# A change to a kernel

A Trainium2 kernel in raw Bass. Each change is traced through the code before it is run; then its result is given, and at the end why.

## The inputs

From the reference program:

~~~python
D_MODEL = 1024
BATCH = 1
SEQ = 256
DEPTH = 2
CHUNK = 64
Q_BLOCK = 128
N_A_LAYERS = DEPTH // 2
N_B_LAYERS = DEPTH - N_A_LAYERS
SSM_GROUP = 16
SSM_GROUPS = D_MODEL // SSM_GROUP
SSM_STATE = 64
DT_MIN = 0.001
DT_MAX = 0.1
N_HEADS = 16
QK_NOPE_DIM = 64
QK_ROPE_DIM = 32
V_HEAD_DIM = 64
Q_LORA_RANK = 256
KV_LORA_RANK = 256
ROPE_THETA = 10000.0
ATTN_SCALE = 1.0 / math.sqrt(QK_NOPE_DIM + QK_ROPE_DIM)
D_FF = ((8 * D_MODEL + 3 * 256 - 1) // (3 * 256)) * 256
EPS = 1e-6
DEPTH_2 = 1
N_META = 16
BLOCK_Q = 128
META_PAD = BLOCK_Q - N_META
ATTN_HEADS = 8
HEAD_DIM = 64
ATTN_WIDTH = ATTN_HEADS * HEAD_DIM
CONV_GROUPS = 8
CONV_WIDTH = 512
CONV_K = 3
D_FF_2 = 2816
NORM_EPS = 1e-6
IN_SPLITS = (ATTN_WIDTH, ATTN_WIDTH, ATTN_WIDTH, ATTN_HEADS,
             CONV_WIDTH, CONV_WIDTH, CONV_WIDTH, D_MODEL, D_MODEL)
IN_COLS = ATTN_WIDTH * 3 + ATTN_HEADS + CONV_WIDTH * 3 + D_MODEL * 2
_drawn_inputs = setup_inputs
def setup_inputs(seed=0):
    out = dict(first_inputs(seed))
    for name, value in second_inputs(seed + 1).items():
        if name != "x":
            out[name + "_2"] = value
    return out
def setup_inputs(seed=0):
    import zlib
    import numpy as np
    out = dict(_drawn_inputs(seed))
    spreads = {}
    factors = {'norm1_g': 8.0,
     'norm2_g': 4.294,
     's5_lam_re': 200.0,
     's5_log_dt': 2.708,
     's5_b_re': 3.537,
     's5_b_im': 3.44,
     's5_c_re': 3.438,
     's5_c_im': 3.49,
     's5_b_glu': 8.0,
     'kv_ada_b': 6.524,
     'kv_norm_g': 8.0,
     'kv_a_norm_g': 8.0,
     'k_nope_norm_g': 8.0,
     'k_rope_norm_g': 8.0,
     'mla_q_norm_g': 8.0,
     'mla_q_nope_norm_g': 8.0,
     'mla_q_rope_norm_g': 8.0,
     'b_forget_2': 95.088,
     'g_ffn2_post_2': 16.714,
     'meta_tokens_2': 6.545,
     'g_ffn1_pre_2': 8.0,
     'g_ffn1_post_2': 8.0,
     'g_mix_pre_2': 4.634,
     'g_mix_post_2': 7.512,
     'g_ffn2_pre_2': 3.071}
    for name, (base, spread) in spreads.items():
        noise = np.random.default_rng([zlib.crc32(name.encode()), seed]).standard_normal(out[name].shape)
        drawn = base * np.exp(spread * noise) if base else spread * noise
        out[name] = __import__('jax').numpy.asarray(drawn.astype(out[name].dtype))
    for name, factor in factors.items():
        out[name] = (out[name] * factor).astype(out[name].dtype)
    return out
~~~

## The kernel

This version passes the check below. Parts that the changes do not touch are left out, as marked.

~~~python
import math
import numpy as np
import concourse.bass as bass
from concourse import mybir
from contextlib import ExitStack
D = 1024
SEQ = 256
NMETA = 16
TALL = SEQ + NMETA
F = 2816
P = 128
KT = D // P
FT = F // P
EPS = 1e-6
HEADS1, NOPE, ROPE, VDIM = 16, 64, 32, 64
QK1 = NOPE + ROPE
HEADS2, DH2 = 8, 64
GROUPS, GCH, NST = 64, 16, 64
PAIRS = GROUPS // 2
CW = 512
SCALE1 = 1.0 / math.sqrt(QK1)
SCALE2 = DH2 ** -0.5
QT2 = ((128, 128), (128, 256), (16, 272))
NEG = -1e30
MAGIC = 1.5 * 2.0 ** 23
MAGIC14 = 1.5 * 2.0 ** 9
TWO_PI = 2.0 * math.pi
# ... lines 28 to 30 left out
PI_IN = 3.1415925
SLOTS = 4
SLOTF = KT * 288
DOWN_K = (0, 6, 12, 17, 22)
C_ID, C_ONE1024, C_ONE256, C_BLK, C_ROT, C_TRI, C_MASK, C_T = 0, 128, 256, 384, 512, 640, 768, 1152
C_INV, C_EPS, C_HPI, C_ONE, C_SEL, C_MAGIC, C_END = 1408, 1409, 1410, 1411, 1412, 1413, 1414
# ... lines 37 to 60 left out
VROWS = [("ada_b", 96), ("kv_ada_b", 16), ("norm1_g", 16), ("norm2_g", 16), ("s5_d", 8), ("s5_b_glu", 8),
         ("kv_norm_g", 8), ("kv_a_norm_g", 2), ("mla_q_norm_g", 2), ("g_ffn1_pre_2", 8), ("g_ffn1_post_2", 8),
         ("g_mix_pre_2", 8), ("g_mix_post_2", 8), ("g_ffn2_pre_2", 8), ("g_ffn2_post_2", 8), ("conv_w_2", 12)]
VAT, _n = {}, 0
for _name, _rows in VROWS:
    VAT[_name] = _n
# ... lines 67 to 69 left out
def build(nc, A, out):
    fp32, i32, f32r = mybir.dt.float32, mybir.dt.int32, mybir.dt.float32r
    ALU, ACT, AX = mybir.AluOpType, mybir.ActivationFunctionType, mybir.AxisListType
    MUL, ADD, SUB = ALU.mult, ALU.add, ALU.subtract
    ctx = ExitStack()
    with ctx:
        def sb(name, shape, dt=fp32):
            return ctx.enter_context(nc.sbuf_tensor(name, shape, dt))
        def sem(name):
            return ctx.enter_context(nc.semaphore(name))
        X = sb("X", [P, KT, TALL])
        SQ = sb("SQ", [P, KT, TALL])
        CN = sb("CN", [P, C_END])
        VEC = sb("VEC", [P, 256])
        VROW = sb("VROW", [P, 2, P])
        MOD = sb("MOD", [P, 112])
        GS = sb("GS", [P, 5, KT])
        GH = sb("GH", [P, 3, KT])
        STD = sb("STD", [P, 512])
        RSTD = sb("RSTD", [P, TALL])
        SG = sb("SG", [P, 2, 2, TALL])
        CROW = sb("CROW", [KT, P])
        CACT = sb("CACT", [P, KT])
        SMALL = sb("SMALL", [P, 64])
        BF = sb("BF", [HEADS2, 1])
        with nc.sbuf_tensor("H", [P, KT, TALL], fp32) as H:
            pass
        HH = sb("HH", [P, KT, TALL], f32r)
        with nc.sbuf_tensor("RING", [P, SLOTS, SLOTF], fp32) as RING:
            pass
        WL = sb("WL", [P, SLOTS, SLOTF], f32r)
        with nc.sbuf_tensor("ARENA", [P, 33000], fp32) as ARENA:
            pass
        PARTS = sb("PARTS", [P, 33000], f32r)
        PS = ctx.enter_context(nc.psum_tensor("PS", [P, 8, 512], fp32))
        def arena(at, *shape, area=ARENA):
            n = 1
            for s in shape:
                n *= s
            v = area[:, at:at + n]
            if len(shape) == 2:
                v = v.rearrange("p (a b) -> p a b", b=shape[1])
            if len(shape) == 3:
                v = v.rearrange("p (a b c) -> p a b c", b=shape[1], c=shape[2])
            return v, at + n
        WH, at = arena(0, SLOTS, KT * 256, area=PARTS)
        S5_AT = at
        HL, at = arena(at, KT, TALL, area=PARTS)
        LAYER_AT = at
        TAB, at = arena(S5_AT, 6, 4, SEQ)
        COS, SIN = TAB[:, 0:3, :, :], TAB[:, 3:6, :, :]
        BT, at = arena(at, 2, KT, P)
        CT, at = arena(at, 3, KT, P)
        LAM, at = arena(at, 6, PAIRS)
        ROWS, at = arena(at, 2, 512)
        WORK = at
        PC2, at = arena(at, 8, 2, SEQ)
        PS2, at = arena(at, 8, 2, SEQ)
        ZC, at = arena(at, 4, 2, SEQ)
        ZS, at = arena(at, 4, 2, SEQ)
        assert at <= 33000
        BRAW, at = arena(WORK, 2, PAIRS, GCH)
        BD, at = arena(at, 2, PAIRS, 32)
        CRAW, at = arena(at, 2, KT, P)
        LROW, at = arena(at, 16, P)
        BTMP, at = arena(at, 2, PAIRS, GCH)
        assert at <= 33000
        XIN = SQ[:, :, :].rearrange("p a b -> p (a b)")[:, 0:2 * D].rearrange("p (a b) -> p a b", b=D)
        QH, at = arena(LAYER_AT, HEADS1, SEQ)
        KH, at = arena(at, HEADS1, SEQ)
        VT, at = arena(at, 2, HEADS1 * VDIM)
        HK, at = arena(at, KT, SEQ)
        OAH, _ = arena(at - KT * SEQ, KT, SEQ, area=PARTS)
        OAL, at = arena(at, KT, SEQ, area=PARTS)
        CKV, at = arena(at, 2, SEQ)
        QA, at = arena(at, 2, SEQ)
        KR, at = arena(at, 3, SEQ)
        COSQ, at = arena(at, SEQ)
        SINQ, at = arena(at, SEQ)
        SQH, at = arena(at, 2, 2 * SEQ)
        SDH, at = arena(at, 2, 2 * SEQ)
        ROT, at = arena(at, 2 * SEQ)
        SM1, at = arena(at, 2, 3 * P)
        PT1, at = arena(at, 2, 3 * P)
        POSF, at = arena(at, 2, SEQ)
        assert at <= 33000
        POSI, at = arena(at, SEQ)
        POSI = POSI.bitcast(i32)
        YB, at = arena(LAYER_AT, KT, TALL)
        MIX_AT = at
        HIDH, at = arena(at, FT, TALL, area=PARTS)
        HIDL, at = arena(at, FT, TALL, area=PARTS)
        assert at <= 33000
        HIDHP, HIDLP = (h.rearrange("p (j two) t -> p j two t", two=2) for h in (HIDH, HIDL))
        at = MIX_AT
        Q2, at = arena(at, 4, TALL)
        K2, at = arena(at, 4, TALL)
        V2, at = arena(at, 3, HEADS2 * DH2)
        CB, at = arena(at, 4, TALL)
        CC, at = arena(at, 4, TALL)
        CU, at = arena(at, 4, TALL + 2)
        GAT, at = arena(at, 2 * KT, TALL)
        FROW, at = arena(at, 6, TALL)
        FQ, at = arena(at, 3, HEADS2)
        O2, at = arena(at, 4, TALL)
        FB, at = arena(at, HEADS2, TALL)
        SM2, at = arena(at, 2, 3, TALL)
        PT2, at = arena(at, 2, 432)
# ... lines 178 to 182 left out
        rot = CN[:, C_ROT:C_ROT + P]
        eps, hpi, one = CN[:, C_EPS:C_EPS + 1], CN[:, C_HPI:C_HPI + 1], CN[:, C_ONE:C_ONE + 1]
        def vec(name, m):
            return VEC[:, VAT[name] + m:VAT[name] + m + 1]
        def w_view(name, *lead):
            w = A[name]
            for l in lead:
                w = w[l]
            return w.rearrange("(k p) c -> p k c", p=P)
        UNITS = []
        AT = {}
        def stream(label, view, kts, c0, c1, width):
            AT[label] = len(UNITS)
            for c in range(c0, c1, width):
                UNITS.append((view[:, kts[0]:kts[1], c:min(c + width, c1)], kts[1] - kts[0], min(width, c1 - c)))
        def stream_ffn(label, gate, g0, up, u0, down):
            AT[label] = len(UNITS)
            UNITS.extend([("ffn", label, None)] * (FT + 16))
            SPLIT.extend(range(AT[label], len(UNITS)))
            FFN[label] = (gate, g0, up, u0, down)
        FFN = {}
        SPLIT = []
# ... lines 205 to 233 left out
        SPLIT_AT = {_u: _n for _n, _u in enumerate(SPLIT)}
        def down_unit(d):
            return (DOWN_K[d % 4 + 1] - DOWN_K[d % 4]) * 256
        def width(u):
            _, a, b = UNITS[u]
            if _ != "ffn":
                return a * b
            d = u - AT[a] - 2 * (FT // 2)
            return KT * 256 if d < 0 else down_unit(d)
        def parts(u, kts, cols):
            return [w[:, u % SLOTS, 0:kts * cols].rearrange("p (k c) -> p k c", c=cols) for w in (WH, WL)]
        def slot(u, kts, cols):
            return RING[:, u % SLOTS, 0:kts * cols].rearrange("p (k c) -> p k c", c=cols)
        w_loaded = [sem(f"w_loaded{s}") for s in range(SLOTS)]
        names = """unit_done rope_used const_loaded x_loaded meta_loaded vrow_zero vrow_loaded c_loaded s5_loaded b_loaded cm_loaded pos_loaded bf_loaded
            tr_ready tr_used lam_ready lam_used bt_ready bt_used ct_ready ct_used bd_ready bd_zero cact_ready cexp_ready lrow_dve lrow_act
            b_terms scan_ready zc_ready zs_ready meta_used row_copied ada_cols turn_raw turn_sin turn_cos xt_ready res_ready norm_sq norm_stat norm_std norm_scaled h_ready
            ada_used bu_ready bu_used prod_ready v_ready z_ready y_ready ysum_ready gelu_ready sig_ready
            silu_ready hid_ready kv_sq kv_stat kv_std kv_norm kr_rot kr_done hp_proj hp_sq hp_stat hp_std hp_scaled hp_rot hp_done
            v_copied hk_scaled hk_ready s_ready s_sb smax_ready exp_ready prob_ready pt_ready pt_copied o_ready o_copied
            rope_sin rope_ang meta_ready qk_copied v2_copied f_act f_dve f_ready fb_ready fq_ready fb_copied fq_copied
            gelu_hi w_hi w_lo norm_hi hid_hi hid_lo o_hi mix_sum mix_hi s2_ready s2_sb s2_max s2_exp s2_prob pt2_ready pt2_copied o2_ready o2_copied
            c_copied u_ready conv_ready gate_ready ya_ready mix_ready mix_part out_tr out_copied stored
            dve_step act_step pool_step""".split()
        S = {n: sem(n) for n in names}
        R_INIT, R_GLU, R_FFN0, R_WO, R_FFN1, R_Y2, R_X2, R_YM, R_XM, R_Y3, R_X3 = range(11)
        NORM_IN = [R_INIT, R_GLU, R_FFN0, R_WO, R_FFN1, R_Y2, R_X2, R_YM, R_XM, R_Y3]
        STAT_BANK = [0, 4, 0, 6, 0, 0, 0, 4, 4, 0]
        N_TOK = [SEQ] * 4 + [TALL] * 6
        FFNS = ["ffn0", "ffn1", "ffn2", "ffn3"]
        FFN_H = [1, 3, 4, 6]
        FFN_OUT = [R_FFN0, R_FFN1, R_Y2, R_Y3]
        MT = FT // 2
        ADA_SHIFT1, ADA_SCALE1, ADA_GATE1, ADA_SHIFT2, ADA_SCALE2, ADA_GATE2 = range(0, 48, 8)
        KV_SHIFT, KV_SCALE = 96, 104
        SCALED = {0: 0, 1: 1, 2: 2, 3: 3, 4: 4, 6: 5, 8: 6}
        IN_PARTS = {1: 0, 3: 1, 4: 2, 6: 3, 8: 4}
        ADA_FIRST = 8
        def ada_in(kt):
            a, b = ADA_FIRST + 5 * kt // 2, ADA_FIRST + 5 * (kt + 1) // 2
            return list(range(a, b))
        assert ada_in(KT - 1)[-1] == 27 and ada_in(0)[0] == ADA_FIRST
        def x_of(n):
            if n in (5, 7, 9):
                return YB
            return X[:, :, TALL - N_TOK[n]:TALL]
        T_ONE = CN[:, C_T:C_T + SEQ]
        block = ctx.enter_context(nc.Block())
        @block.sync
        def _(sp):
            def take(u, dst, src, iteration=None, per=4):
                if u >= SLOTS:
                    sp.wait_ge(S["unit_done"], u - SLOTS + 1 if iteration is None
                               else iteration * per + (u - SLOTS + 1))
                sp.dma_start(dst, src).then_inc(w_loaded[u % SLOTS], 16)
            u = 0
            while u < len(UNITS):
# ... lines 291 to 297 left out
                def pair(j, q, i):
                    take(u + 2 * q, slot(u + 2 * q, KT, 256), gate[:, :, j + g0, :], i)
                    take(u + 2 * q + 1, slot(u + 2 * q + 1, KT, 256), up[:, :, j + up0, :], i)
# ... lines 301 to 340 left out
            def turned(kt):
                pc, ps = PC2[:, 4 * (kt % 2):4 * (kt % 2) + 4], PS2[:, 4 * (kt % 2):4 * (kt % 2) + 4]
                pool.wait_ge(S["prod_ready"], 2 * kt + 2)
                nc.gpsimd.tensor_tensor(pc[:, :, 0, :], pc[:, :, 0, :], ps[:, :, 1, :], ADD)
                nc.gpsimd.tensor_tensor(pc[:, :, 1, :], pc[:, :, 1, :], ps[:, :, 0, :], SUB).then_inc(S["v_ready"], 1)
# ... lines 346 to 355 left out
        def _(act):
            steps = [0]
            def link(ins):
                steps[0] += 1
                ins.then_inc(S["act_step"], 1)
                act.wait_ge(S["act_step"], steps[0])
            def squares(n, label=None):
                x, T = x_of(n), N_TOK[n]
                for m in range(KT):
                    if label is not None and m == KT - 2:
                        w_highs(label, 0, 1)
                    act.wait_ge(S["res_ready"], KT * NORM_IN[n] + m + 1)
                    nc.scalar.activation(SQ[:, m, 0:T], x[:, m, :], ACT.Square).then_inc(S["norm_sq"], 1)
            def std(n):
                T = N_TOK[n]
                act.wait_ge(S["norm_stat"], n + 1)
                link(nc.scalar.activation(STD[:, 0:T], PS[:, STAT_BANK[n], 0:T], ACT.Ln, bias=eps))
                nc.scalar.activation(RSTD[:, 0:T], STD[:, 0:T], ACT.Exp, scale=-0.5).then_inc(S["norm_std"], 1)
            def shift(n, col):
                for m in range(KT):
                    act.wait_ge(S["norm_scaled"], KT * SCALED[n] + m + 1)
                    nc.scalar.activation(H[:, m, 0:SEQ], H[:, m, 0:SEQ], ACT.Identity,
                                         bias=MOD[:, col + m:col + m + 1]).then_inc(S["h_ready"], 1)
            def high(n, col=None):
                T = N_TOK[n]
                for m in range(KT):
                    act.wait_ge(S["norm_scaled"], KT * SCALED[n] + m + 1)
                    if col is None:
                        ins = nc.scalar.copy(HH[:, m, 0:T], SQ[:, m, 0:T])
                    else:
                        ins = nc.scalar.activation(HH[:, m, 0:T], SQ[:, m, 0:T], ACT.Identity,
                                                   bias=MOD[:, col + m:col + m + 1])
                    ins.then_inc(S["norm_hi"], 1)
            def w_high(u, i=None, at=None):
                n = 16 * (u // SLOTS + 1)
                act.wait_ge(w_loaded[u % SLOTS], n if i is None else i * 16 + n)
                w = width(u if at is None else at)
                nc.scalar.copy(WH[:, u % SLOTS, 0:w], RING[:, u % SLOTS, 0:w]).then_inc(S["w_hi"], 1)
            def w_highs(label, *which):
                for n in which:
                    w_high(AT[label] + n)
            def silu_ffn(f):
                T, u0, base = (SEQ if f < 2 else TALL), AT[FFNS[f]], MT * f
                def pair(j, p, q, i=None):
                    act.wait_ge(S["unit_done"], j * 2 + (u0 + 2))
                    if not (isinstance(j, int) and j < 2):
                        act.wait_ge(S["hid_lo"], j + (base - 1))
                    nc.scalar.activation(SG[:, p, :, 0:T], PS[:, 4 * p:4 * p + 2, 0:T], ACT.Silu)\
                        .then_inc(S["silu_ready"], 1)
                    w_high(u0 + 2 * q + 4, i)
                    act.wait_ge(S["hid_ready"], j + (base + 1))
                    nc.scalar.copy(HIDHP[:, j, :, 0:T], SG[:, p, :, 0:T]).then_inc(S["hid_hi"], 1)
                    w_high(u0 + 2 * q + 5, i)
# ... lines 409 to 449 left out
            def row_copy(s):
                act.wait_ge(S["unit_done"], 2 * s + 2)
                if s >= 2:
                    act.wait_ge(S["ada_cols"], s - 1)
                nc.scalar.copy(ROWS[:, s % 2, :], PS[:, 4 + 2 * (s % 2), :]).then_inc(S["row_copied"], 1)
            def turn_raw(kt):
                if kt >= 3:
                    act.wait_ge(S["zs_ready"], kt - 2)
                    act.wait_ge(S["zc_ready"], kt - 2)
                m = SIN[:, kt % 3, :, :]
                for q in range(4):
                    ins = nc.scalar.activation(m[:, q, :], T_ONE, ACT.Identity, scale=LAM[:, 1, 4 * kt + q:4 * kt + q + 1],
                                               bias=CN[:, C_MAGIC:C_MAGIC + 1])
                ins.then_inc(S["turn_raw"], 1)
            def table(kt):
                act.wait_ge(S["turn_cos"], kt + 1)
                k = kt % 3
                nc.scalar.activation(SIN[:, k, :, :], COS[:, k, :, :], ACT.Sin, scale=2 * PI_IN)
                link(nc.scalar.activation(COS[:, k, :, :], COS[:, k, :, :], ACT.Abs))
                nc.scalar.activation(COS[:, k, :, :], COS[:, k, :, :], ACT.Sin, scale=-TWO_PI, bias=hpi)\
                    .then_inc(S["turn_sin"], 1)
# ... lines 471 to 497 left out
            for c in range(4):
                act.wait_ge(S["unit_done"], AT["glu"] + c + 1)
                if c >= 2:
                    act.wait_ge(S["res_ready"], KT * R_GLU + 2 * (c - 1))
                for half in range(2):
                    nc.scalar.activation(SG[:, c % 2, half, 0:SEQ], PS[:, 2 * (c % 2) + half, 0:SEQ], ACT.Sigmoid,
                                         bias=vec("s5_b_glu", 2 * c + half)).then_inc(S["sig_ready"], 1)
                if c < 2:
                    w_highs("ffn0", c)
# ... lines 507 to 512 left out
            std(2)
            act.dma_start(POSI[NOPE:QK1, :], A["positions"].broadcast_to([ROPE, SEQ])).then_inc(S["pos_loaded"], 16)
            act.wait_ge(S["rope_ang"], 1)
            nc.scalar.activation(SINQ[NOPE:QK1, :], POSF[NOPE:QK1, 0, :], ACT.Sin)
# ... lines 517 to 522 left out
            shift(2, 48 + ADA_SHIFT1)
            act.wait_ge(S["unit_done"], AT["kva"] + 1)
            for b in range(3):
                rows = P if b < 2 else QK1
                nc.scalar.activation(SQ[0:rows, b, 0:SEQ], PS[0:rows, b, 0:SEQ], ACT.Square).then_inc(S["kv_sq"], 1)
            act.wait_ge(S["unit_done"], AT["dq"] + 1)
            for b in range(3, 5):
                nc.scalar.activation(SQ[:, b, 0:SEQ], PS[:, b, 0:SEQ], ACT.Square).then_inc(S["kv_sq"], 1)
            act.wait_ge(S["kv_stat"], 1)
            nc.scalar.activation(STD[:, :], PS[:, 5, :], ACT.Ln, bias=eps)
            link(nc.scalar.activation(SDH[0:QK1, 0, 0:SEQ], PS[0:QK1, 6, 0:SEQ], ACT.Ln, bias=eps[0:QK1]))
            nc.scalar.activation(STD[:, :], STD[:, :], ACT.Exp, scale=-0.5).then_inc(S["kv_std"], 1)
            nc.scalar.activation(SDH[0:QK1, 0, 0:SEQ], SDH[0:QK1, 0, 0:SEQ], ACT.Exp, scale=-0.5).then_inc(S["kv_std"], 1)
            for s in range(17):
                if s < 16:
                    rows = NOPE if s < 8 else QK1
                    if s in (11, 15):
                        act.wait_ge(S["unit_done"], AT["uq"] + (s - 7) // 4)
                    else:
                        act.wait_ge(S["hp_proj"], s + 1 if s < 11 else s)
                    if s >= 2:
                        act.wait_ge(S["hp_stat"], s - 1)
                    nc.scalar.activation(SQH[0:rows, s % 2, :], PS[0:rows, s % 2, :], ACT.Square).then_inc(S["hp_sq"], 1)
                if s in (4, 8):
                    c = s // 4 - 1
                    act.wait_ge(S["unit_done"], AT["kvb"] + c + 1)
                    for tt in range(2):
                        nc.scalar.copy(VT[:, tt, c * 512:(c + 1) * 512], PS[:, 6 + tt, :]).then_inc(S["v_copied"], 1)
                if s >= 1:
                    s1 = s - 1
                    rows = NOPE if s1 < 8 else QK1
                    act.wait_ge(S["hp_stat"], s1 + 1)
                    if s1 >= 2:
                        act.wait_ge(S["hp_scaled"], s1 - 1)
                    if s1 == 0:
                        act.wait_ge(S["kv_norm"], 1)
                    sd = SDH[0:rows, s1 % 2, :]
                    link(nc.scalar.activation(sd, PS[0:rows, 2 + s1 % 2, :], ACT.Ln, bias=eps[0:rows]))
                    nc.scalar.activation(sd, sd, ACT.Exp, scale=-0.5).then_inc(S["hp_std"], 1)
            for h in range(HEADS1 + 2):
                if h < HEADS1:
                    act.wait_ge(S["smax_ready"], h + 1)
                    q, k = SM1[:, h % 2, 0:P], SM1[:, h % 2, P:3 * P]
                    b = 4 * (h % 2)
                    nc.scalar.activation(q, q, ACT.Exp, bias=SMALL[:, b:b + 1], accum_out=SMALL[:, b + 2:b + 3])
                    nc.scalar.activation(k, k, ACT.Exp, bias=SMALL[:, b + 1:b + 2], accum_out=SMALL[:, b + 3:b + 4])\
                        .then_inc(S["exp_ready"], 1)
                if 1 <= h <= HEADS1:
# ... lines 571 to 598 left out
            for i, (dst, label) in enumerate(((Q2, "q2"), (Q2, "q2"), (K2, "k2"), (K2, "k2"))):
                c = i % 2
                act.wait_ge(S["unit_done"], AT[label] + c + 1)
                nc.scalar.activation(dst[:, 2 * c:2 * c + 2, :], PS[:, 2 * i:2 * i + 2, 0:TALL], ACT.Copy,
                                     scale=SCALE2 if label == "q2" else 1.0).then_inc(S["qk_copied"], 1)
                w_highs("q2", 4 + i)
            act.wait_ge(S["unit_done"], AT["v2"] + 2)
            for tt, rows in enumerate((P, P, NMETA)):
                nc.scalar.copy(V2[0:rows, tt, :], PS[0:rows, tt, :]).then_inc(S["v2_copied"], 1)
            w_highs("cin", 1, 2)
            act.wait_ge(S["unit_done"], AT["f2"] + 1)
            w_highs("cin", 3)
            act.wait_ge(S["bf_loaded"], 16)
            link(nc.scalar.activation(FROW[0:HEADS2, 0, :], PS[0:HEADS2, 3, 0:TALL], ACT.Identity, bias=BF[:, :]))
            link(nc.scalar.activation(FROW[0:HEADS2, 1, :], FROW[0:HEADS2, 0, :], ACT.Abs))
            link(nc.scalar.activation(FROW[0:HEADS2, 2, :], FROW[0:HEADS2, 1, :], ACT.Exp, scale=-1.0))
            nc.scalar.activation(FROW[0:HEADS2, 3, :], FROW[0:HEADS2, 2, :], ACT.Ln, bias=one[0:HEADS2]).then_inc(S["f_act"], 1)
            for i in range(4):
                dst = CB if i < 2 else CC
                act.wait_ge(S["unit_done"], AT["cin"] + i + 1)
                c = i % 2
                nc.scalar.copy(dst[:, 2 * c:2 * c + 2, :], PS[:, 4 + 2 * c:6 + 2 * c, 0:TALL]).then_inc(S["c_copied"], 1)
                w_highs("cin", 4 + i)
            w_highs("cin", 8, 9)
            for i in range(8):
                act.wait_ge(S["unit_done"], AT["gates"] + i + 1)
                c = i % 2
                nc.scalar.activation(GAT[:, 2 * i:2 * i + 2, :], PS[:, 2 * c:2 * c + 2, 0:TALL], ACT.Sigmoid)\
# ... lines 627 to 629 left out
            for h in range(HEADS2):
                act.wait_ge(S["fb_ready"], h + 1)
                nc.scalar.activation(FB[:, h, :], PS[:, 4 + h % 4, 0:TALL], ACT.Copy, scale=-1.0).then_inc(S["fb_copied"], 1)
            for h in range(HEADS2 + 2):
                if h < HEADS2:
# ... lines 635 to 669 left out
        def _(dve):
            steps = [0]
            def link(ins):
                steps[0] += 1
                ins.then_inc(S["dve_step"], 1)
                dve.wait_ge(S["dve_step"], steps[0])
            V = nc.vector
            def rstd(n):
                dve.wait_ge(S["norm_std"], n + 1)
            def scaled(n, gains, dst, done):
                x, T = x_of(n), N_TOK[n]
                for m in range(KT):
                    V.scalar_tensor_tensor(dst[:, m, 0:T], x[:, m, :], gains[:, m:m + 1], RSTD[:, 0:T], MUL, MUL)\
                        .then_inc(S[done], 1)
# ... lines 684 to 699 left out
            def w_low(u, i=None, at=None):
                n = SPLIT_AT[u] + 1
                dve.wait_ge(S["w_hi"], n if i is None else i * 4 + n)
                w = width(u if at is None else at)
                V.tensor_tensor(WL[:, u % SLOTS, 0:w], RING[:, u % SLOTS, 0:w], WH[:, u % SLOTS, 0:w].bitcast(fp32), SUB)\
                    .then_inc(S["w_lo"], 1)
            def w_lows(label, *which):
                for n in which:
                    w_low(AT[label] + n)
            def ffn(f):
                T, u0, base = (SEQ if f < 2 else TALL), AT[FFNS[f]], MT * f
                def pair(j, p, q, i=None):
                    dve.wait_ge(S["silu_ready"], j + (base + 1))
                    V.tensor_tensor(SG[:, p, :, 0:T], SG[:, p, :, 0:T], PS[:, 4 * p + 2:4 * p + 4, 0:T], MUL)\
                        .then_inc(S["hid_ready"], 1)
                    w_low(u0 + 2 * q + 4, i)
                    dve.wait_ge(S["hid_hi"], j + (base + 1))
                    V.tensor_tensor(HIDLP[:, j, :, 0:T], SG[:, p, :, 0:T], HIDHP[:, j, :, 0:T].bitcast(fp32), SUB)\
                        .then_inc(S["hid_lo"], 1)
                    w_low(u0 + 2 * q + 5, i)
# ... lines 720 to 745 left out
            def post(n, k, units=None):
                rstd(n)
                for m in range(KT):
                    ins = V.scalar_tensor_tensor(YB[:, m, :], YB[:, m, :], GH[:, k, m:m + 1], RSTD[:, :], MUL, MUL)
                link(ins)
                for m in range(KT):
                    V.tensor_tensor(X[:, m, :], X[:, m, :], YB[:, m, :], ADD).then_inc(S["res_ready"], 1)
                if units is not None:
                    w_lows(*units)
# ... lines 755 to 757 left out
            L = [LROW[0:PAIRS, r, :] for r in range(16)]
            dt = LROW[0:PAIRS, 3, 0:2].unsqueeze(2).broadcast_to([PAIRS, 2, NST])
            def by_dt(r):
                return LROW[0:PAIRS, r, :].rearrange("p (g n) -> p g n", g=2)
# ... lines 762 to 790 left out
            def modulation(c0, c1):
                link(V.tensor_tensor(MOD[:, c0:c1], PS[:, 7, c0:c1], VEC[:, c0:c1], ADD))
            def gain(k, col, g):
                return V.scalar_tensor_tensor(GS[:, k, :], MOD[:, col:col + KT], 1.0, VEC[:, g:g + KT], ADD, MUL)
# ... lines 795 to 801 left out
            def turns(kt):
                m, f = SIN[:, kt % 3, :, :], COS[:, kt % 3, :, :]
                lam = [[LAM[:, k, 4 * kt + q:4 * kt + q + 1] for q in range(4)] for k in range(4)]
                dve.wait_ge(S["turn_raw"], kt + 1)
                link(V.tensor_scalar(m, m, MAGIC, None, SUB))
                for q in range(4):
                    ins = V.scalar_tensor_tensor(f[:, q, :], T_ONE, lam[2][q], m[:, q, :], MUL, SUB)
                link(ins)
                for q in range(4):
                    ins = V.scalar_tensor_tensor(f[:, q, :], T_ONE, lam[3][q], f[:, q, :], MUL, ADD)
                link(ins)
                V.tensor_scalar(f, f, 0.5, -0.5, ALU.min, ALU.max).then_inc(S["turn_cos"], 1)
# ... lines 814 to 835 left out
            def turned_in(kt):
                dve.wait_ge(S["turn_sin"], kt + 1)
                dve.wait_ge(S["bu_ready"], kt + 1)
                if kt >= 2:
                    dve.wait_ge(S["zs_ready"], kt - 1)
                    dve.wait_ge(S["zc_ready"], kt - 1)
                bu = PS[:, 0:4, :].rearrange("p q (a t) -> p q a t", a=2)
                for tab, dst in ((COS, PC2), (SIN, PS2)):
                    t = tab[:, kt % 3, :, :].unsqueeze(2).broadcast_to([P, 4, 2, SEQ])
                    V.tensor_tensor(dst[:, 4 * (kt % 2):4 * (kt % 2) + 4], bu, t, MUL).then_inc(S["prod_ready"], 1)
            def y_sum(kt):
                dve.wait_ge(S["y_ready"], kt + 1)
                V.scalar_tensor_tensor(H[:, kt, 0:SEQ], H[:, kt, 0:SEQ], vec("s5_d", kt), PS[:, 5, 0:SEQ], MUL, ADD)\
                    .then_inc(S["ysum_ready"], 1)
# ... lines 850 to 896 left out
            R = slice(NOPE, QK1)
# ... lines 898 to 907 left out
            scaled(2, GS[:, 2, :], H, "norm_scaled")
            dve.wait_ge(S["kv_std"], 2)
            for i in range(2):
                V.scalar_tensor_tensor(CKV[:, i, :], PS[:, i, 0:SEQ], vec("kv_a_norm_g", i), STD[:, 0:SEQ], MUL, MUL)
                V.scalar_tensor_tensor(QA[:, i, :], PS[:, 3 + i, 0:SEQ], vec("mla_q_norm_g", i), STD[:, SEQ:], MUL, MUL)
            V.scalar_tensor_tensor(KR[0:QK1, 0, :], PS[0:QK1, 2, 0:SEQ], VEC[0:QK1, VAT["k96"]:VAT["k96"] + 1],
                                   SDH[0:QK1, 0, 0:SEQ], MUL, MUL).then_inc(S["kv_norm"], 1)
            dve.wait_ge(S["rope_sin"], 1)
            dve.wait_ge(S["kr_rot"], 1)
            V.tensor_tensor(KR[R, 1, :], PS[R, 7, 0:SEQ], SINQ[R, :], MUL)
            link(V.tensor_tensor(KR[R, 2, :], KR[R, 0, :], COSQ[R, :], MUL))
            link(V.tensor_tensor(KR[R, 1, :], KR[R, 1, :], KR[R, 2, :], ADD))
            V.tensor_copy(KH[R, :, :], KR[R, 1, :].unsqueeze(1).broadcast_to([ROPE, HEADS1, SEQ])).then_inc(S["kr_done"], 1)
            def two(ap):
                return ap.rearrange("p a t -> p (a t)")
            for s in range(17):
                if s < 16:
                    rows, dst, g = (NOPE, KH, VAT["k96"]) if s < 8 else (QK1, QH, VAT["q96"])
                    h = 2 * (s % 8)
                    dve.wait_ge(S["hp_std"], s + 1)
                    sd = SDH[0:rows, s % 2, :]
                    V.scalar_tensor_tensor(two(dst[0:rows, h:h + 2, :]), PS[0:rows, s % 2, :], VEC[0:rows, g:g + 1], sd, MUL, MUL)\
                        .then_inc(S["hp_scaled"], 1)
                if s >= 9:
                    s1 = s - 9
                    dve.wait_ge(S["hp_rot"], s1 + 1)
                    q = QH[R, 2 * s1:2 * s1 + 2, :]
                    sin, cos = (t[R, :].unsqueeze(1).broadcast_to([ROPE, 2, SEQ]) for t in (SINQ, COSQ))
                    V.tensor_tensor(ROT[R, :].rearrange("p (a t) -> p a t", a=2),
                                    PS[R, 4 + s1 % 2, :].rearrange("p (a t) -> p a t", a=2), sin, MUL).then_inc(S["rope_used"], 1)
                    link(V.tensor_tensor(q, q, cos, MUL))
                    V.tensor_tensor(two(q), two(q), ROT[R, :], ADD).then_inc(S["hp_done"], 1)
                    dve.wait_ge(S["hp_done"], s1 + 1)
            def heads_low(k):
                dve.wait_ge(S["o_hi"], k + 1)
                V.tensor_tensor(OAL[:, k, :], PS[:, 4 + k % 2, 0:SEQ], OAH[:, k, :].bitcast(fp32), SUB).then_inc(S["o_copied"], 1)
            for h in range(HEADS1 + 1):
                if h < HEADS1:
                    dve.wait_ge(S["s_ready"], h + 1)
                    if h >= 2:
                        dve.wait_ge(S["pt_ready"], h - 1)
                    v, b = SM1[:, h % 2, :], 4 * (h % 2)
# ... lines 950 to 952 left out
                    V.reduce_max(SMALL[:, b:b + 1], v[:, 0:P], AX.X, negate=True)
                    V.reduce_max(SMALL[:, b + 1:b + 2], v[:, P:], AX.X, negate=True).then_inc(S["smax_ready"], 1)
                if h >= 1:
                    g = h - 1
# ... lines 957 to 966 left out
            for m in range(KT):
                if m % 2 == 0:
                    dve.wait_ge(S["unit_done"], AT["wo"] + m // 2 + 1)
                V.scalar_tensor_tensor(X[:, m, NMETA:], PS[:, (6 + m) % 8, 0:SEQ], MOD[:, 48 + ADA_GATE1 + m:49 + ADA_GATE1 + m],
                                       X[:, m, NMETA:], MUL, ADD).then_inc(S["res_ready"], 1)
                if m == 1:
                    w_lows("ffn1", 0, 1)
# ... lines 974 to 977 left out
            def gains(name):
                return VEC[:, VAT[name]:VAT[name] + KT]
# ... lines 980 to 988 left out
            V.tensor_tensor_scan(FROW[0:HEADS2, 5, :], one[0:HEADS2].broadcast_to([HEADS2, TALL]), FROW[0:HEADS2, 4, :],
                                 0.0, MUL, ADD).then_inc(S["f_ready"], 1)
            link(V.memset(CU[:, :, 0:2], 0.0))
            w_lows("cin", 4, 5, 6, 7)
            for c in range(2):
                dve.wait_ge(S["c_copied"], 4)
                dve.wait_ge(S["unit_done"], AT["cin"] + 4 + c + 1)
                V.tensor_tensor(CU[:, 2 * c:2 * c + 2, 2:], CC[:, 2 * c:2 * c + 2, :], PS[:, 4 + 2 * c:6 + 2 * c, 0:TALL], MUL)\
                    .then_inc(S["u_ready"], 1)
# ... lines 998 to 1071 left out
        def _(pe):
            def mm(o, lhsT, rhs, start, stop):
                return nc.tensor.matmul(o, lhsT, rhs, start=start, stop=stop)
            def loaded(u, i=None):
                n = 16 * (u // SLOTS + 1)
                pe.wait_ge(w_loaded[u % SLOTS], n if i is None else i * 16 + n)
            def stat(n):
                T = N_TOK[n]
                for m in range(KT):
                    pe.wait_ge(S["norm_sq"], KT * n + m + 1)
                    ins = mm(PS[:, STAT_BANK[n], 0:T], ones1024, SQ[:, m, 0:T], m == 0, m == KT - 1)
                ins.then_inc(S["norm_stat"], 1)
            def linear(u, banks, src, T, first=None, k0=0):
                loaded(u)
                _, kts, cols = UNITS[u]
                w = slot(u, kts, cols)
                for t, b in enumerate(banks):
                    for k in range(kts):
                        if first is not None and t == 0:
                            pe.wait_ge(S[first[0]], first[1] + k + 1)
                        ins = mm(PS[:, b, 0:T], w[:, k, t * P:(t + 1) * P], src[:, k, 0:T], k == 0, k == kts - 1)
                ins.then_inc(S["unit_done"], 1)
            def split(u, i=None, per=4):
                n = SPLIT_AT[u] + 1
                pe.wait_ge(S["w_lo"], n if i is None else i * per + n)
            def mm3(o, w, x, start, stop):
                (wh, wl), (xh, xl) = w, x
                mm(o, wl, xh, start, False)
                mm(o, wh, xh, False, False)
                return mm(o, wh, xl, False, stop)
            def linear3(u, banks, src, T, first=None):
                split(u)
                _, kts, cols = UNITS[u]
                w = parts(u, kts, cols)
                for t, b in enumerate(banks):
                    for k in range(kts):
                        if first is not None and t == 0:
                            pe.wait_ge(S[first[0]], first[1] + k + 1)
                        ins = mm3(PS[:, b, 0:T], [v[:, k, t * P:(t + 1) * P] for v in w], [v[:, k, 0:T] for v in src],
                                  k == 0, k == kts - 1)
                ins.then_inc(S["unit_done"], 1)
            def ada_rows(s):
                if s >= 2:
                    pe.wait_ge(S["row_copied"], s - 1)
                for h in range(2):
                    u = 2 * s + h
                    loaded(u)
                    w = slot(u, KT, 256)
                    for k in range(KT):
                        g = slice(32 * (k % 4), 32 * (k % 4) + 32)
                        ins = mm(PS[g, 4 + 2 * (s % 2), h * 256:(h + 1) * 256], CACT[:, k:k + 1].broadcast_to([P, 32]), w[:, k, :], k < 4, k >= 4)
                    ins.then_inc(S["unit_done"], 1)
            def ada_cols(s):
                pe.wait_ge(S["row_copied"], s + 1)
                if s >= 4:
                    pe.wait_ge(S["ada_used"], 1)
                for m in range(4):
                    ins = mm(PS[:, 7, 4 * s + m:4 * s + m + 1], ROWS[:, s % 2, m * P:(m + 1) * P], CN[:, C_SEL:C_SEL + 1], True, True)
                ins.then_inc(S["ada_cols"], 1)
# ... lines 1131 to 1221 left out
            def b_u(kt):
                pe.wait_ge(S["h_ready"], kt + 1)
                if kt == 0:
                    pe.wait_ge(S["bt_used"], 1)
                else:
                    pe.wait_ge(S["prod_ready"], 2 * kt)
                for a in range(2):
                    for q in range(4):
                        rows = slice(32 * q, 32 * q + 32)
                        ins = mm(PS[:, q, a * SEQ:(a + 1) * SEQ], BT[rows, a, kt, :], H[rows, kt, 0:SEQ], True, True)
                ins.then_inc(S["bu_ready"], 1)
            def y_of(kt):
                pe.wait_ge(S["zc_ready"], kt + 1)
                pe.wait_ge(S["zs_ready"], kt + 1)
                if kt >= 1:
                    pe.wait_ge(S["ysum_ready"], kt)
                terms = ((0, ZC, 0), (1, ZS, 1), (2, ZS, 0), (2, ZC, 1))
                for n, (c, z, a) in enumerate(terms):
                    for q in range(4):
                        rows = slice(32 * q, 32 * q + 32)
                        ins = mm(PS[rows, 5, 0:SEQ], CT[:, c, kt, rows], z[:, q, a, :], n == 0, n == 3)
                ins.then_inc(S["y_ready"], 1)
# ... lines 1244 to 1272 left out
            for b, (c0, n) in enumerate(((0, P), (P, P), (192, QK1))):
                for k in range(KT):
# ... lines 1275 to 1278 left out
                    ins = mm(PS[0:n, b, 0:SEQ], w[:, k, c0:c0 + n], HK[:, k, :], k == 0, k == KT - 1)
            ins.then_inc(S["unit_done"], 1)
            linear(AT["dq"], [3, 4], H, SEQ, first=("h_ready", KT * 2))
            pe.wait_ge(S["kv_sq"], 5)
            for i, (b, c0) in enumerate(((0, 0), (3, SEQ))):
                for k in range(2):
                    mm(PS[:, 5, c0:c0 + SEQ], ones256, SQ[:, b + k, 0:SEQ], k == 0, k == 1)
            mm(PS[0:QK1, 6, 0:SEQ], blk[0:QK1, 0:QK1], SQ[0:QK1, 2, 0:SEQ], True, True).then_inc(S["kv_stat"], 1)
            pe.wait_ge(S["kv_norm"], 1)
            mm(PS[0:QK1, 7, 0:SEQ], rot[0:QK1, 0:QK1], KR[0:QK1, 0, :], True, True).then_inc(S["kr_rot"], 1)
            def project(s):
                c, i = s // 4, s % 4
                kv = c < 2
                u = AT["kvb"] + c if kv else AT["uq"] + c - 2
                if i == 0:
                    loaded(u)
                cols, per, rows, src = (1024, 128, NOPE, CKV) if kv else (768, QK1, QK1, QA)
                w = slot(u, 2, cols)
                if s >= 2:
                    pe.wait_ge(S["hp_scaled"], s - 1)
                for j in range(2):
                    c0 = (2 * i + j) * per
                    for k in range(2):
                        ins = mm(PS[0:rows, s % 2, j * SEQ:(j + 1) * SEQ], w[:, k, c0:c0 + rows], src[:, k, :], k == 0, k == 1)
                if kv and i == 3:
                    ins.then_inc(S["hp_proj"], 1)
                    heads = w.rearrange("p k (h c) -> p k h c", c=128)
                    if c == 0:
                        pe.wait_ge(S["kr_done"], 1)
                    else:
                        pe.wait_ge(S["v_copied"], 2)
                    for tt in range(2):
                        for k in range(2):
                            ins = mm(PS[:, 6 + tt, :], CKV[:, k, tt * P:(tt + 1) * P], heads[:, k, :, NOPE:], k == 0, k == 1)
                    ins.then_inc(S["unit_done"], 1)
                elif i == 3:
                    ins.then_inc(S["unit_done"], 1)
                else:
                    ins.then_inc(S["hp_proj"], 1)
            def mean_square(s):
                rows = NOPE if s < 8 else QK1
                pe.wait_ge(S["hp_sq"], s + 1)
                if s >= 2:
                    pe.wait_ge(S["hp_std"], s - 1)
                mm(PS[0:rows, 2 + s % 2, :], blk[0:rows, 0:rows], SQH[0:rows, s % 2, :], True, True).then_inc(S["hp_stat"], 1)
            for s in range(18):
                if s < 16:
                    project(s)
                if 1 <= s <= 16:
                    mean_square(s - 1)
                if s >= 10:
                    s1 = s - 10
                    pe.wait_ge(S["hp_scaled"], 8 + s1 + 1)
                    if s1 >= 2:
                        pe.wait_ge(S["rope_used"], s1 - 1)
                    mm(PS[0:QK1, 4 + s1 % 2, :], rot[0:QK1, 0:QK1], QH[0:QK1, 2 * s1:2 * s1 + 2, :].rearrange("p a t -> p (a t)"),
                       True, True).then_inc(S["hp_rot"], 1)
            pe.wait_ge(S["hp_done"], 8)
            pe.wait_ge(S["v_copied"], 4)
            for h in range(HEADS1 + 2):
                if h < HEADS1:
                    if h >= 2:
                        pe.wait_ge(S["s_sb"], h - 1)
                    mm(PS[:, h % 2, 0:P], QH[0:QK1, h, 0:P], KH[0:QK1, h, 0:P], True, True)
                    mm(PS[:, h % 2, P:3 * P], QH[0:QK1, h, P:], KH[0:QK1, h, :], True, True).then_inc(S["s_ready"], 1)
                if 1 <= h <= HEADS1:
                    g = h - 1
# ... lines 1346 to 1351 left out
                if h >= 2:
# ... lines 1353 to 1358 left out
                    mm(PS[r, o, 0:SEQ], VT[:, 0, g * VDIM:(g + 1) * VDIM], PT1[:, g % 2, 0:SEQ], True, False)
                    mm(PS[r, o, P:SEQ], VT[:, 1, g * VDIM:(g + 1) * VDIM], PT1[:, g % 2, SEQ:], False, True).then_inc(S["o_ready"], 1)
            for c in range(4):
                linear3(AT["wo"] + c, [(6 + 2 * c) % 8, (7 + 2 * c) % 8], (OAH, OAL), SEQ, first=("o_copied", 0) if c == 0 else None)
# ... lines 1363 to 1372 left out
            for c in range(2):
# ... lines 1374 to 1376 left out
                for tt, (t0, n) in enumerate(tokens):
                    for k in range(KT):
                        ins = mm3(PS[0:n, tt, c * 256:(c + 1) * 256], [v[:, k, t0:t0 + n] for v in (HH, HL)],
                                  [v[:, k, :] for v in w], k == 0, k == KT - 1)
                ins.then_inc(S["unit_done"], 1)
            u = AT["f2"]
            split(u)
            w = parts(u, KT, HEADS2)
            for k in range(KT):
                ins = mm3(PS[0:HEADS2, 3, 0:TALL], [v[:, k, :] for v in w], [v[:, k, :] for v in (HH, HL)], k == 0, k == KT - 1)
            ins.then_inc(S["unit_done"], 1)
            pe.wait_ge(S["qk_copied"], 4)
            for i in range(6):
# ... lines 1390 to 1412 left out
            for h in range(HEADS2 + 2):
                if h < HEADS2:
# ... lines 1415 to 1419 left out
                    mm(PS[:, 2 * p, P:3 * P], Q2[r, m, P:2 * P], K2[r, m, 0:2 * P], True, True)
                    mm(PS[0:NMETA, 2 * p + 1, 0:TALL], Q2[r, m, 2 * P:], K2[r, m, :], True, True).then_inc(S["s2_ready"], 1)
                if 1 <= h <= HEADS2:
                    g = h - 1
# ... lines 1424 to 1467 left out
_INS = ["x", "c", "positions", "ada_w", "ada_b", "norm1_g", "norm2_g", "ffn_w_gate", "ffn_w_up", "ffn_w_down",
# ... lines 1469 to 1474 left out
def kernel(**inputs):
# ... lines 1476 to 1480 left out
    def give(name, a):
        a = np.ascontiguousarray(a)
        arrays[f"in_{name}"] = a
        aps[name] = nc.dram_tensor(f"in_{name}", a.shape, _mybir.dt.from_np(a.dtype), kind="ExternalInput").ap()
# ... lines 1485 to 1487 left out
    out = nc.dram_tensor("out", (1, SEQ, D), _mybir.dt.float32, kind="ExternalOutput").ap()
# ... lines 1489 to 1491 left out
~~~

## The check

Each version is built for the chip and then run in the instruction-level simulator with its race detector on. The run must end, and the outputs must be finite and agree with the reference within bounds. A version can fail by a data race, a semaphore race, a deadlock, NaN or inf, wrong values, a read of memory that it has not written, or a refusal by the build. The simulator fills memory that was never written with NaN and refuses most reads of bytes that still belong to an earlier tile. The race detector takes semaphore waits and drains, with what follows from them, as order. Queue order serves between TensorE's matmuls and transposes, except in the row-tile case below; on another engine it does not order a compute instruction's write after an earlier compute instruction's read, whatever the distance. It also counts as data races, when nothing orders them, two engines on one PSUM bank and 32-partition quadrant, reads included; two matmuls from different row tiles of one tiling mode into one bank and quadrant; and two Pool instructions in which different Q7 cores both read or both write the same 16 partitions, the cores being counted from each operand's start partition. A wait on an engine's compute instruction covers its earlier compute instructions. Most reads of SBUF or PSUM bytes last written under another tensor's name are refused, padding included.

## Change 1, to the kernel above

~~~diff
--- before.py
+++ after.py
@@ -114,6 +114,7 @@
             return v, at + n
         WH, at = arena(0, SLOTS, KT * 256, area=PARTS)
         S5_AT = at
+        SDH, _ = arena(0, HEADS1, 2 * SEQ)
         HL, at = arena(at, KT, TALL, area=PARTS)
         LAYER_AT = at
         TAB, at = arena(S5_AT, 6, 4, SEQ)
@@ -147,7 +148,6 @@
         COSQ, at = arena(at, SEQ)
         SINQ, at = arena(at, SEQ)
         SQH, at = arena(at, 2, 2 * SEQ)
-        SDH, at = arena(at, 2, 2 * SEQ)
         ROT, at = arena(at, 2 * SEQ)
         SM1, at = arena(at, 2, 3 * P)
         PT1, at = arena(at, 2, 3 * P)
@@ -249,7 +249,7 @@
             tr_ready tr_used lam_ready lam_used bt_ready bt_used ct_ready ct_used bd_ready bd_zero cact_ready cexp_ready lrow_dve lrow_act
             b_terms scan_ready zc_ready zs_ready meta_used row_copied ada_cols turn_raw turn_sin turn_cos xt_ready res_ready norm_sq norm_stat norm_std norm_scaled h_ready
             ada_used bu_ready bu_used prod_ready v_ready z_ready y_ready ysum_ready gelu_ready sig_ready
-            silu_ready hid_ready kv_sq kv_stat kv_std kv_norm kr_rot kr_done hp_proj hp_sq hp_stat hp_std hp_scaled hp_rot hp_done
+            silu_ready hid_ready kv_sq kv_stat kv_std kv_norm kr_rot kr_done hp_proj hp_sq hp_stat hp_ln hp_raw hp_std hp_scaled hp_rot hp_done
             v_copied hk_scaled hk_ready s_ready s_sb smax_ready exp_ready prob_ready pt_ready pt_copied o_ready o_copied
             rope_sin rope_ang meta_ready qk_copied v2_copied f_act f_dve f_ready fb_ready fq_ready fb_copied fq_copied
             gelu_hi w_hi w_lo norm_hi hid_hi hid_lo o_hi mix_sum mix_hi s2_ready s2_sb s2_max s2_exp s2_prob pt2_ready pt2_copied o2_ready o2_copied
@@ -552,13 +552,13 @@
                     s1 = s - 1
                     rows = NOPE if s1 < 8 else QK1
                     act.wait_ge(S["hp_stat"], s1 + 1)
-                    if s1 >= 2:
-                        act.wait_ge(S["hp_scaled"], s1 - 1)
                     if s1 == 0:
                         act.wait_ge(S["kv_norm"], 1)
-                    sd = SDH[0:rows, s1 % 2, :]
-                    link(nc.scalar.activation(sd, PS[0:rows, 2 + s1 % 2, :], ACT.Ln, bias=eps[0:rows]))
-                    nc.scalar.activation(sd, sd, ACT.Exp, scale=-0.5).then_inc(S["hp_std"], 1)
+                    nc.scalar.activation(SDH[0:rows, s1, :], PS[0:rows, 2 + s1 % 2, :], ACT.Ln, bias=eps[0:rows]).then_inc(S["hp_ln"], 1)
+                    if s1 % 4 == 3:
+                        sd = SDH[0:rows, s1 - 3:s1 + 1, :]
+                        act.wait_ge(S["hp_ln"], s1 + 1)
+                        nc.scalar.activation(sd, sd, ACT.Exp, scale=-0.5).then_inc(S["hp_std"], 1)
             for h in range(HEADS1 + 2):
                 if h < HEADS1:
                     act.wait_ge(S["smax_ready"], h + 1)
@@ -920,24 +920,34 @@
             V.tensor_copy(KH[R, :, :], KR[R, 1, :].unsqueeze(1).broadcast_to([ROPE, HEADS1, SEQ])).then_inc(S["kr_done"], 1)
             def two(ap):
                 return ap.rearrange("p a t -> p (a t)")
-            for s in range(17):
+            def pair_of(s):
+                dst, g = (KH, VAT["k96"]) if s < 8 else (QH, VAT["q96"])
+                rows = NOPE if s < 8 else QK1
+                h = 2 * (s % 8)
+                return rows, two(dst[0:rows, h:h + 2, :]), g
+            for s in range(18):
                 if s < 16:
-                    rows, dst, g = (NOPE, KH, VAT["k96"]) if s < 8 else (QK1, QH, VAT["q96"])
-                    h = 2 * (s % 8)
-                    dve.wait_ge(S["hp_std"], s + 1)
-                    sd = SDH[0:rows, s % 2, :]
-                    V.scalar_tensor_tensor(two(dst[0:rows, h:h + 2, :]), PS[0:rows, s % 2, :], VEC[0:rows, g:g + 1], sd, MUL, MUL)\
-                        .then_inc(S["hp_scaled"], 1)
-                if s >= 9:
-                    s1 = s - 9
-                    dve.wait_ge(S["hp_rot"], s1 + 1)
-                    q = QH[R, 2 * s1:2 * s1 + 2, :]
-                    sin, cos = (t[R, :].unsqueeze(1).broadcast_to([ROPE, 2, SEQ]) for t in (SINQ, COSQ))
-                    V.tensor_tensor(ROT[R, :].rearrange("p (a t) -> p a t", a=2),
-                                    PS[R, 4 + s1 % 2, :].rearrange("p (a t) -> p a t", a=2), sin, MUL).then_inc(S["rope_used"], 1)
-                    link(V.tensor_tensor(q, q, cos, MUL))
-                    V.tensor_tensor(two(q), two(q), ROT[R, :], ADD).then_inc(S["hp_done"], 1)
-                    dve.wait_ge(S["hp_done"], s1 + 1)
+                    rows, v, _ = pair_of(s)
+                    if s in (11, 15):
+                        dve.wait_ge(S["unit_done"], AT["uq"] + (s - 7) // 4)
+                    else:
+                        dve.wait_ge(S["hp_proj"], s + 1 if s < 11 else s)
+                    V.tensor_copy(v, PS[0:rows, s % 2, :]).then_inc(S["hp_raw"], 1)
+                if s % 4 == 1 and s >= 5:
+                    dve.wait_ge(S["hp_std"], s // 4)
+                    dve.wait_ge(S["hp_raw"], s - 1)
+                    for s1 in range(s - 5, s - 1):
+                        rows, v, g = pair_of(s1)
+                        V.scalar_tensor_tensor(v, v, VEC[0:rows, g:g + 1], SDH[0:rows, s1, :], MUL, MUL).then_inc(S["hp_scaled"], 1)
+            for s1 in range(8):
+                dve.wait_ge(S["hp_rot"], s1 + 1)
+                q = QH[R, 2 * s1:2 * s1 + 2, :]
+                sin, cos = (t[R, :].unsqueeze(1).broadcast_to([ROPE, 2, SEQ]) for t in (SINQ, COSQ))
+                V.tensor_tensor(ROT[R, :].rearrange("p (a t) -> p a t", a=2),
+                                PS[R, 4 + s1 % 2, :].rearrange("p (a t) -> p a t", a=2), sin, MUL).then_inc(S["rope_used"], 1)
+                link(V.tensor_tensor(q, q, cos, MUL))
+                V.tensor_tensor(two(q), two(q), ROT[R, :], ADD).then_inc(S["hp_done"], 1)
+                dve.wait_ge(S["hp_done"], s1 + 1)
             def heads_low(k):
                 dve.wait_ge(S["o_hi"], k + 1)
                 V.tensor_tensor(OAL[:, k, :], PS[:, 4 + k % 2, 0:SEQ], OAH[:, k, :].bitcast(fp32), SUB).then_inc(S["o_copied"], 1)
@@ -1295,7 +1305,7 @@
                 cols, per, rows, src = (1024, 128, NOPE, CKV) if kv else (768, QK1, QK1, QA)
                 w = slot(u, 2, cols)
                 if s >= 2:
-                    pe.wait_ge(S["hp_scaled"], s - 1)
+                    pe.wait_ge(S["hp_raw"], s - 1)
                 for j in range(2):
                     c0 = (2 * i + j) * per
                     for k in range(2):
@@ -1319,20 +1329,19 @@
                 rows = NOPE if s < 8 else QK1
                 pe.wait_ge(S["hp_sq"], s + 1)
                 if s >= 2:
-                    pe.wait_ge(S["hp_std"], s - 1)
+                    pe.wait_ge(S["hp_ln"], s - 1)
                 mm(PS[0:rows, 2 + s % 2, :], blk[0:rows, 0:rows], SQH[0:rows, s % 2, :], True, True).then_inc(S["hp_stat"], 1)
-            for s in range(18):
+            for s in range(17):
                 if s < 16:
                     project(s)
-                if 1 <= s <= 16:
+                if s >= 1:
                     mean_square(s - 1)
-                if s >= 10:
-                    s1 = s - 10
-                    pe.wait_ge(S["hp_scaled"], 8 + s1 + 1)
-                    if s1 >= 2:
-                        pe.wait_ge(S["rope_used"], s1 - 1)
-                    mm(PS[0:QK1, 4 + s1 % 2, :], rot[0:QK1, 0:QK1], QH[0:QK1, 2 * s1:2 * s1 + 2, :].rearrange("p a t -> p (a t)"),
-                       True, True).then_inc(S["hp_rot"], 1)
+            for s1 in range(8):
+                pe.wait_ge(S["hp_scaled"], 8 + s1 + 1)
+                if s1 >= 2:
+                    pe.wait_ge(S["rope_used"], s1 - 1)
+                mm(PS[0:QK1, 4 + s1 % 2, :], rot[0:QK1, 0:QK1], QH[0:QK1, 2 * s1:2 * s1 + 2, :].rearrange("p a t -> p (a t)"),
+                   True, True).then_inc(S["hp_rot"], 1)
             pe.wait_ge(S["hp_done"], 8)
             pe.wait_ge(S["v_copied"], 4)
             for h in range(HEADS1 + 2):
~~~

### Trace

1. Hunks in order.
- Hunk 1: `SDH` becomes `arena(0, HEADS1, 2 * SEQ)`, ARENA columns 0..8191, shape [P, 16, 512].
- Hunk 2: the old two-slot `SDH` leaves the layer area; `ROT`, `SM1`, `PT1`, `POSF`, `POSI` move down 1024 floats.
- Hunk 3: new semaphores `hp_ln`, `hp_raw`.
- Hunk 4 (ScalarE): `Ln` writes `SDH[0:rows, s1, :]` and increments `hp_ln`; `Exp` runs once per four slots and increments `hp_std`; the wait on `hp_scaled` and the `link` go.
- Hunk 5 (VectorE): a new `tensor_copy` reads `PS[0:rows, s % 2, :]` into `KH`/`QH` (`hp_raw`); scaling runs in place in groups of four; the rope loop follows separately.
- Hunk 6 (TensorE): `project` waits on `hp_raw` in place of `hp_scaled`.
- Hunk 7 (TensorE): `mean_square` waits on `hp_ln` in place of `hp_std`; the rotation matmuls move into a later loop.

2. The new place of `SDH`. `WH, at = arena(0, SLOTS, KT * 256, area=PARTS)` covers 4 × 2048 = 8192 floats of PARTS. `SDH` covers 16 × 512 = 8192 floats of ARENA. ARENA is allocated in a block that closes at once and PARTS, of the same shape, follows it, so by that construction the two ranges are the same bytes under two names. Does `SDH` get read before it is written under its own name? The first access is `link(nc.scalar.activation(SDH[0:QK1, 0, 0:SEQ], PS[0:QK1, 6, 0:SEQ], ACT.Ln, ...))`, a write; `Exp` and the `KR` line read only that range. In the loop `Ln` writes `SDH[0:rows, s1, :]` in full. The groups are slots 0..3 and 4..7 with 64 rows, 8..11 and 12..15 with 96 rows, so each `Exp` reads only rows that its four `Ln` wrote.

3. Do those writes destroy live weights? TensorE's last printed use of `WH` before this phase is in ffn0 (left out). The first `SDH` write follows `kv_stat`, which a later matmul increments; the Trainium skill, "TensorE: Matmul & The Clock Gate", states that matmuls end in program order, so the earlier weight reads are complete. The units used in this phase go through `slot`, that is `RING`. TensorE's next reader is `linear3(AT["wo"] + c, ...)`, after `w_high` rewrites `WH[:, u % SLOTS, 0:w]` on all partitions. Where ScalarE issues `w_highs` for `wo` is left out (lines 507 to 512, 517 to 522 and 571 to 598); if it came before the `SDH` writes the weights would be lost, and this cannot be settled from the printed lines.

4. The readers of projection banks 0 and 1. TensorE's `project(s)` writes `PS[0:rows, s % 2, ...]` and its last matmul into that bank increments `hp_proj` (or `unit_done` for s = 11, 15). `hp_proj` counts: s = 0..10 give 1..11, s = 12..14 give 12..14.
- ScalarE, unchanged: `act.wait_ge(S["hp_proj"], s + 1 if s < 11 else s)`, then `activation(SQH[0:rows, s % 2, :], PS[0:rows, s % 2, :], ACT.Square)`.
- VectorE, new: `dve.wait_ge(S["hp_proj"], s + 1 if s < 11 else s)`, then `V.tensor_copy(v, PS[0:rows, s % 2, :])`.
Before the change VectorE read this bank after `hp_std >= s + 1`, which came through `hp_stat` from `hp_sq`, so after the Square. That wait went with the removed block.

5. Trip s = 0 by hand. TensorE passes `kv_norm >= 1`, issues the `kr_rot` matmul, then four matmuls into bank 0, partitions 0..63; `hp_proj` = 1. ScalarE waits only `hp_proj >= 1` and reads bank 0, partitions 0..63. VectorE's waits so far: `kv_std >= 2`, `rope_sin`, `kr_rot`, its own `dve_step` links, `hp_proj >= 1`. Does any follow the Square? `kv_std` is incremented by the two `Exp` lines that precede the loop on ScalarE; `kr_rot` and `hp_proj` = 1 come from matmuls issued before `mean_square(0)`, the first to wait on `hp_sq`. `rope_sin` has no printed increment; the `Sin` on `SINQ` and the gap after it stand before the loop. In the other direction ScalarE has no wait on `hp_raw` or `kr_done` before the Square. The two reads cover bank 0, quadrants 0 and 1, from two engines, with no order either way. The Trainium skill, "PSUM — Partial Sum Buffer", states that a ScalarE read with a VectorE read on one bank and quadrant raises the collision error, and the check counts it as a data race.

6. Later trips. s = 1: bank 1, `hp_proj >= 2`; TensorE's order is `project(0)`, `project(1)`, `mean_square(0)`, so nothing from `hp_sq` is implied. s = 6: bank 0, `hp_proj >= 7`; `project(6)` follows `mean_square(4)`, giving `hp_sq >= 5`, while the Square of s = 6 is number 7. VectorE's `hp_std >= 1` from s = 5 covers ScalarE up to trip 4. s = 15: bank 1, partitions 0..95, both wait `unit_done >= AT["uq"] + 2`. The pair is unordered on every trip examined.

7. Bank reuse. `project(s)` waits `hp_raw >= s - 1`, the copy of s − 2. The Square of s − 2 is covered because `mean_square(s - 2)`, waiting `hp_sq >= s - 1`, is issued one trip earlier. `mean_square(s)` waits `hp_ln >= s - 1`, the `Ln` that read bank 2 + s % 2 at s − 2. Both hold.

8. Counts and cycles. `hp_std` reaches 4, at s1 = 3, 7, 11, 15. VectorE waits `s // 4` = 1, 2, 3, 4 at s = 5, 9, 13, 17 and scales 0..3, 4..7, 8..11, 12..15, after `hp_raw >= s - 1` = 4, 8, 12, 16. At s = 5 `hp_std >= 1` needs `mean_square(3)`, issued after `project(4)`, which needs `hp_raw >= 3`; VectorE has given 6 by then. At s = 17 it needs `mean_square(15)`, after `project(15)` with `hp_raw >= 14`. `hp_scaled` reaches 16, as `8 + s1 + 1` needs at s1 = 7. `rope_used` and `hp_done` reach 8. No cycle forms.

9. Same-engine neighbours. `Exp` follows `act.wait_ge(S["hp_ln"], s1 + 1)`, which covers the four `Ln`. The overwrite of slot 0 at s1 = 0 follows `kv_norm >= 1`, the `KR` read. The in-place scaling follows the `hp_raw` wait. The rope's in-place write of `q` follows `hp_rot`, hence `hp_scaled`. Operands start at partition 0 in the copy and scaling, with one PSUM input at most; the `Exp` free size is 2048. All legal.

10. Weighing. The build has nothing visible to refuse and the waits all resolve. The unordered ScalarE and VectorE reads of bank 0 at s = 0 stand on every schedule, since no wait links them, and recur on later trips. The overlap of `SDH` with `WH` is only a possible fault, depends on unprinted lines, and would show later, at `wo`. The forecast is a data race in the form of a PSUM bank conflict between the Square and the new `tensor_copy`.

Verdict before the run: it fails with a data race (chance of passing: 3 in 100).

### Result

The version failed with a data race.

~~~text
PsumBankConflict: PSUM bank conflict (core 0): Activation READ(PS) and the earlier DVE READ(PS) both use PSUM bank 0, partitions 0-31, and nothing orders them: the earlier instruction is DVE instruction #383 and engine Activation is only synchronized with DVE instructions through #378.
Prior Instruction I-3061 : DVE TensorCopy wait:S[hp_proj]>=1 out=[dt.float32@ARENA_set+14464:[[33000, 64], [1, 512]]] in=[dt.float32@PS_set:[[4096, 64], [1, 512]]]  update:S[hp_raw]++1
Current Instruction I-1366 : ACT Activation wait:S[hp_proj]>=1 out=[dt.float32@ARENA_set+27008:[[33000, 64], [1, 512]]] in=[dt.float32@PS_set:[[4096, 64], [1, 512]], 0, 1, 0] func=ActivationFunctionType.Square  update:S[hp_sq]++1
~~~

## Why change 1 failed

Another version passed the same check. Against the failing version:

~~~diff
--- before.py
+++ after.py
@@ -536,13 +536,12 @@
             for s in range(17):
                 if s < 16:
                     rows = NOPE if s < 8 else QK1
-                    if s in (11, 15):
-                        act.wait_ge(S["unit_done"], AT["uq"] + (s - 7) // 4)
-                    else:
-                        act.wait_ge(S["hp_proj"], s + 1 if s < 11 else s)
+                    act.wait_ge(S["hp_raw"], s + 1)
                     if s >= 2:
                         act.wait_ge(S["hp_stat"], s - 1)
-                    nc.scalar.activation(SQH[0:rows, s % 2, :], PS[0:rows, s % 2, :], ACT.Square).then_inc(S["hp_sq"], 1)
+                    h = 2 * (s % 8)
+                    raw = (KH if s < 8 else QH)[0:rows, h:h + 2, :].rearrange("p a t -> p (a t)")
+                    nc.scalar.activation(SQH[0:rows, s % 2, :], raw, ACT.Square).then_inc(S["hp_sq"], 1)
                 if s in (4, 8):
                     c = s // 4 - 1
                     act.wait_ge(S["unit_done"], AT["kvb"] + c + 1)
~~~

Change 1 gives projection banks 0 and 1 a second reader released by the same semaphore as the first. I-3061 is `V.tensor_copy(v, PS[0:rows, s % 2, :])` and I-1366 is `activation(SQH[0:rows, s % 2, :], PS[0:rows, s % 2, :], ACT.Square)`, both at s = 0: 64 partitions of bank 0, each behind `hp_proj>=1` alone. ScalarE has no wait on `hp_raw`, and VectorE none that follows `hp_sq`. The deciding rule, from the check and the message: two engines on one PSUM bank and quadrant need an order, reads included. In the passing kernel VectorE's read stood behind `dve.wait_ge(S["hp_std"], s + 1)`, which descends from `hp_sq` through `hp_stat`.

The repair cures it: the Square waits `act.wait_ge(S["hp_raw"], s + 1)` and reads `raw`, the SBUF copy in `KH` or `QH`, so VectorE is the bank's sole reader in this loop. The in-place scaling of that copy waits on `hp_std`, which ScalarE increments after the Square.

A chip would be harmed where the two reads overlap in time (not run): the Trainium skill, "PSUM — Partial Sum Buffer", states that such overlapping reads raise the collision error and mostly return wrong data.

The repair leaves `SDH` over `WH`; that version passed.

The trace in hindsight. Steps 4 and 5 decided it, naming the exact pair, bank and trip. Step 8 has a count that holds at VectorE's own `hp_std` wait at s = 5 but not at the wait in `project(4)`: "VectorE has given 6 by then"; that figure includes copies at s = 4 and 5, which follow `project(4)`. `hp_raw >= 3` is met by the copy at s = 2, so no cycle forms. Step 3 rested on left-out lines; the passing version keeps that `SDH` placement and agreed with the reference, so the `wo` weights survive in the simulator. Step 5's remark on `rope_sin` also rested on left-out lines; the message shows no order between the two reads.

To carry over. When a change adds or moves a PSUM read to an earlier wait, list the other engines' reads of that bank and quadrant and find the semaphore chain between them; two readers released by the same matmul semaphore are unordered unless such a chain links them.
